# A change to a kernel

A Trainium2 kernel in raw Bass. Each change is traced through the code before it is run; then its result is given, and at the end why.

## The inputs

From the reference program:

~~~python
D_MODEL = 1024
BATCH = 1
SEQ = 1024
DEPTH = 1
DEC_BATCH = 8
DEC_SEQ = 16
PAST_LEN = 512
CHUNK = 64
RET_HEADS = 4
RET_DK = 128
RET_DV = 128
ROPE_BASE = 10000.0
ATT_HEADS = 4
ATT_HEAD_DIM = 128
IDX_HEADS = 8
IDX_DIM = 64
TOPK_MAX = 256
Q_BLOCK = 128
NUM_BUCKETS = 32
MAX_DISTANCE = 128
N_GROUPS = 4
EXPERTS_PER_GROUP = 8
N_EXPERTS = N_GROUPS * EXPERTS_PER_GROUP
TOP_E = 2
D_EXPERT = 256
ROW_BLOCK = 128
EPS = 1e-6
NEG_INF = -1e30
RET_WIDTH = RET_HEADS * RET_DV
ATT_WIDTH = ATT_HEADS * ATT_HEAD_DIM
MIX_WIDTH = RET_WIDTH + ATT_WIDTH
PROJ_SIZES = (RET_HEADS * RET_DK, RET_HEADS * RET_DK, RET_WIDTH, RET_WIDTH, ATT_WIDTH, ATT_WIDTH, ATT_WIDTH, IDX_HEADS * IDX_DIM, IDX_DIM, IDX_HEADS)
N_PROJ = 2 * RET_HEADS * RET_DK + 2 * RET_WIDTH + 3 * ATT_WIDTH + IDX_HEADS * IDX_DIM + IDX_DIM + IDX_HEADS
kernel_name = 'hybrid_retention_dsa_hmoe_stream'
_drawn_inputs = setup_inputs
def setup_inputs(seed: int = 0) -> dict:
    key = jax.random.key(seed)
    ks = jax.random.split(key, 20)
    f32 = jnp.float32
    def nrm(k, shape, scale):
        return jax.random.normal(k, shape, f32) * scale
    return {
        'x_prompt': nrm(ks[0], (BATCH, SEQ, D_MODEL), 1.0),
        'x_sample': nrm(ks[1], (DEC_BATCH, DEC_SEQ, D_MODEL), 1.0),
        'cache_attn_k': nrm(ks[2], (DEPTH, DEC_BATCH, PAST_LEN, ATT_HEADS, ATT_HEAD_DIM), 1.0),
        'cache_attn_v': nrm(ks[3], (DEPTH, DEC_BATCH, PAST_LEN, ATT_HEADS, ATT_HEAD_DIM), 1.0),
        'cache_idx_k': nrm(ks[4], (DEPTH, DEC_BATCH, PAST_LEN, IDX_DIM), 1.0),
        'state_ret': nrm(ks[5], (DEPTH, DEC_BATCH, RET_HEADS, RET_DK, RET_DV), 1.0),
        'rel_bias': nrm(ks[6], (NUM_BUCKETS, ATT_HEADS), 0.1),
        'g_mix': 1.0 + nrm(ks[7], (DEPTH, D_MODEL), 0.01),
        'w_in': nrm(ks[8], (DEPTH, D_MODEL, N_PROJ), D_MODEL ** -0.5),
        'g_ret': 1.0 + nrm(ks[9], (DEPTH, RET_WIDTH), 0.01),
        'w_out': nrm(ks[10], (DEPTH, MIX_WIDTH, D_MODEL), MIX_WIDTH ** -0.5),
        'g_ffn': 1.0 + nrm(ks[11], (DEPTH, D_MODEL), 0.01),
        'w_group': nrm(ks[12], (DEPTH, D_MODEL, N_GROUPS), D_MODEL ** -0.5),
        'b_group': nrm(ks[13], (DEPTH, N_GROUPS), 0.01),
        'w_expert_router': nrm(ks[14], (DEPTH, D_MODEL, N_GROUPS, EXPERTS_PER_GROUP), D_MODEL ** -0.5),
        'b_expert_router': nrm(ks[15], (DEPTH, N_GROUPS, EXPERTS_PER_GROUP), 0.01),
        'w_gate': nrm(ks[16], (DEPTH, N_EXPERTS, D_MODEL, D_EXPERT), D_MODEL ** -0.5),
        'w_up': nrm(ks[17], (DEPTH, N_EXPERTS, D_MODEL, D_EXPERT), D_MODEL ** -0.5),
        'w_down': nrm(ks[18], (DEPTH, N_EXPERTS, D_EXPERT, D_MODEL), D_EXPERT ** -0.5),
        'g_final': 1.0 + nrm(ks[19], (D_MODEL,), 0.01),
    }
def setup_inputs(seed=0):
    import zlib
    import numpy as np
    out = dict(_drawn_inputs(seed))
    spreads = {}
    factors = {'rel_bias': 4.443,
     'b_group': 5.485,
     'b_expert_router': 11.05,
     'g_final': 181.986,
     'g_ret': 4.652,
     'g_ffn': 2.695}
    for name, (base, spread) in spreads.items():
        noise = np.random.default_rng([zlib.crc32(name.encode()), seed]).standard_normal(out[name].shape)
        drawn = base * np.exp(spread * noise) if base else spread * noise
        out[name] = __import__('jax').numpy.asarray(drawn.astype(out[name].dtype))
    for name, factor in factors.items():
        out[name] = (out[name] * factor).astype(out[name].dtype)
    return out
~~~

## The kernel

This version passes the check below. Parts that the changes do not touch are left out, as marked.

~~~python
import math
from contextlib import ExitStack
import numpy as np
import concourse.bass as bass
from concourse import mybir
F32 = mybir.dt.float32
I32 = mybir.dt.int32
F32R = mybir.dt.float32r
ALU = mybir.AluOpType
ACT = mybir.ActivationFunctionType
AX = mybir.AxisListType.X
P = 128
D = 1024
# ... lines 14 to 16 left out
T = TP + 1
# ... lines 18 to 22 left out
NG, EPG = 4, 8
NE = NG * EPG
DE = 256
NOVER = 17
NBLK = NE + NOVER
EPS = 1e-6
NEG = -1e30
# ... lines 30 to 32 left out
SCORES = [P * (b + 1) for b in range(FIRST_B, TP)] + [PAST + P]
NSC = len(SCORES)
WORDS = 53200
EXPERT_W = 2 * KD * DE + 2 * D
HEAD_W = 2 * P + 6
BY_DVE, BY_ACT = (0, 1, 2), (3, 4, 5, 6)
# ... lines 39 to 43 left out
def decays():
    return (1.0 - np.exp2(-5.0 - np.arange(RH))).astype(np.float64)
def const_table():
    i = np.arange(P)
    blk = (i[None, :] // NS) == (i[:, None] // NS)
    parts = {
        "ident": np.eye(P),
        "rows_b": (i[:, None] // NS) == np.arange(NB)[None, :],
        "same": blk,
        "other": np.where(blk, 0, NEG),
        "rep16": (i[:, None] < NS) & ((i[None, :] % NS) == i[:, None]),
        "thr_sign": np.tile([SCORES[j] - 2 * topk(j) + 1.5 for j in BY_ACT], (P, 1)),
        "before": i[:, None] < i[None, :],
        "ones": np.ones((P, P)),
# ... lines 58 to 64 stand in the diff
    at, n = {}, 0
    for k, a in parts.items():
        at[k] = (n, n + a.shape[1])
        n += a.shape[1]
    return np.concatenate([a.astype(np.float32) for a in parts.values()], 1), at
def head_tables():
    i = np.arange(P)
# ... lines 72 to 74 left out
    return np.concatenate([np.concatenate([
        np.where(dif >= 0, kd * x ** -(i[:, None] + 1.0), 0),
        np.where((dif >= 0) & blk, kd * x ** -(i[:, None] % NS + 1.0), 0),
        np.stack([kd * x ** (P - 1.0 - i), kd * x ** (NS - 1.0 - i % NS), x ** (i + 1.0), x ** (i % NS + 1.0),
                  np.full(P, x ** P), np.full(P, x ** NS)], 1)], 1) for x in decays()], 1).astype(np.float32)
def rotary_tables():
    half = P // 2
    inv = np.float32(10000.0) ** (-np.arange(half, dtype=np.float32) / np.float32(half))
    pos = np.concatenate([np.arange(SEQ), np.tile(PAST + np.arange(NS), NB)]).astype(np.float32)
    ang = (pos[:, None] * inv[None, :]).astype(np.float32).astype(np.float64)
    cos, sin = np.cos(ang), np.concatenate([-np.sin(ang), np.sin(ang)], 1)
    return [np.ascontiguousarray(a.reshape(T, P, -1).transpose(1, 0, 2)).astype(np.float32) for a in (cos, sin)]
def bucket_onehot():
    rel = np.arange(-255, 128)
    nb = BUCKETS // 2
    exact = nb // 2
    n = np.abs(rel)
    nf = np.maximum(n, 1).astype(np.float32)
    far = exact + (np.log(nf / np.float32(exact)) / np.float32(math.log(MAXDIST / exact)) * np.float32(nb - exact)).astype(np.int32)
    b = np.where(rel > 0, nb, 0) + np.where(n < exact, n, np.minimum(far, nb - 1))
    return np.pad((b[None, :] == np.arange(BUCKETS)[:, None]).astype(np.float32), ((0, 0), (0, 1)))
CONST, CAT = const_table()
LATE = CAT["before"][0]
# ... lines 98 to 100 left out
def build(nc, i_, o_):
    ctx = ExitStack()
    with ctx:
# ... lines 104 to 106 left out
        def bank(n, start=0, width=512):
            return psum[:, 512 * n + start:512 * n + start + width]
        def sem(name):
            return ctx.enter_context(nc.semaphore(name))
        top, places = [0], []
        def place(at, words, pattern=None, dtype=F32, **kw):
            places.append(at)
            a = nc.alloc_sbuf_tensor_at(f"place{len(places)}", [P, words], dtype, offset=arena_at + 4 * at, align_bytes=4)[:, :]
            return a.rearrange(pattern, **kw) if pattern else a
        def take(words, pattern=None, **kw):
            top[0] += words
            return place(top[0] - words, words, pattern, **kw)
        def take_rounded(words, pattern=None, **kw):
            return take(words, pattern, dtype=F32R, **kw)
# ... lines 121 to 124 left out
        def C(name):
            start, end = CAT[name]
            return cst[:, start:end] if start < LATE else cst_late[:, start - LATE:end - LATE]
# ... lines 128 to 145 left out
        mark_hi = top[0]
        top[0] = mark_mix
# ... lines 148 to 154 left out
        top[0] = mark_hi
# ... lines 156 to 160 left out
        top[0] = mark_hi + KD * 648
# ... lines 162 to 176 left out
        top[0] = mark_mix + 4 * NTOK + KD * 512
        qkT = [take(2 * P) for _ in range(2)]
        assert top[0] <= mark
        top[0] = mark_hi
        w_hi, w_lo = (take_rounded(KD * 512, "p (k n) -> p k n", k=KD) for _ in range(2))
# ... lines 182 to 194 left out
        w4_first = place(mark_mix + 4 * NTOK, KD * 384, "p (k n) -> p k n", k=KD)
        top[0] = mark_hi
        w4_hi, w4_lo = (take_rounded(KD * 384, "p (k n) -> p k n", k=KD) for _ in range(2))
        w4_raw = place(mark_hi + KD * 384, KD * 384, "p (k n) -> p k n", k=KD)
# ... lines 199 to 203 left out
        prob = [take(D) for _ in range(2)]
        probT_at = top[0]
        probT = [take(D, "p (s q) -> p s q", s=8) for _ in range(2)]
# ... lines 207 to 209 left out
        tie_count = [place(probT_at + D * n, D) for n in range(2)]
        last_reached = [place(probT_at + sum(SCORES[:j]) // 4, n // 4).bitcast(mybir.dt.uint8) for j, n in enumerate(SCORES)]
        w_out = place(mark_h, 8 * D, "p (c n) -> p c n", c=8)
        w_out_lo = place(mark_h, 8 * D, "p (c n) -> p c n", F32R, c=8)
        g_ffn = place(mark_h + 8 * D, D)
# ... lines 215 to 223 stand in the diff
        slots = take(2 * T, "p (j t) -> p j t", j=2).bitcast(I32)
        gates = take(2 * T, "p (j t) -> p j t", j=2)
        block_frames = take(NBLK).bitcast(I32)
        over_meta = take(NOVER + 1).bitcast(I32)
        mark_route = top[0]
        h2 = [take(D) for _ in range(2)]
        h2T = [take(D, "p (k n) -> p k n", k=KD) for _ in range(2)]
        mix_hi = [take_rounded(D, "p (c n) -> p c n", c=8) for _ in range(2)]
        w_route = take(KD * 36, "p (k n) -> p k n", k=KD)
        b_route = take(36)
# ... lines 234 to 249 stand in the diff
        w_dn = [place(a + 2 * KD * DE, 2 * D, "p (k n) -> p k n", k=2) for a in w_up_at]
        top[0] = mark_route
        x_rows = [take(D) for _ in range(2)]
        xT = [take(D, "p (k n) -> p k n", k=KD) for _ in range(2)]
        silu6, hid = ([take(DE) for _ in range(2)] for _ in range(2))
        hidT = [take(DE, "p (k n) -> p k n", k=2) for _ in range(2)]
        y_rows = [take(D) for _ in range(2)]
        frames_now = [take(1).bitcast(I32) for _ in range(2)]
        top[0] = mark_h
        y_in = [[take(D) for _ in range(2)] for _ in range(2)]
        out_rows, sq7 = ([take(D) for _ in range(2)] for _ in range(2))
        g_final = take(D)
        ssq7, rstd7 = take(T), take(T)
        assert top[0] <= mark
        back_to(mark)
        consts_in = sem("consts_in")
        x_landed = [sem(f"x_landed{n}") for n in range(3)]
        w_idx_in, small_in = sem("w_idx_in"), sem("small_in")
        ssq_done, ms_done, rstd_done, h_done, tr_done, hT_done = (sem(n) for n in ("ssq_done", "ms_done", "rstd_done", "h_done", "tr_done", "hT_done"))
        proj1_done, proj1_read = sem("proj1_done"), sem("proj1_read")
        pool_set, zeroed = sem("pool_set"), sem("zeroed")
        bias_ps, bias_vec_done, bias_out, bias_in = sem("bias_ps"), sem("bias_vec_done"), sem("bias_out"), sem("bias_in")
        both_same, both_cross, iq_zero_done = sem("both_same"), sem("both_cross"), sem("iq_zero_done")
        idx_out = sem("idx_out")
        idx_done, relu_done, acc_done = sem("idx_done"), sem("relu_done"), sem("acc_done")
        dve = sem("dve")
        low_done, hi_done, lo_done = sem("low_done"), sem("hi_done"), sem("lo_done")
        pair_in = [sem(f"pair_in{n}") for n in range(2)]
        w_raw_in, w_hi_done, w_lo_done = sem("w_raw_in"), sem("w_hi_done"), sem("w_lo_done")
        rot_in, head_in = sem("rot_in"), [sem(f"head_in{n}") for n in range(2)]
        pivot_done, signs_done, search_done, ret_done = (sem(n) for n in (
            "pivot_done", "signs_done", "search_done", "ret_done"))
        (proj_done, proj_rot, proj_copied, rot_done, kdec_done, vzero_done, qzero_done, gate_done, qkT_ps, qkT_done,
         sc_ps, sc_done, o_ps, o_done, u_ps, state_done, var_done, sd_done, on_done, mix_ps, mix_done) = (sem(n) for n in (
            "proj_done", "proj_rot", "proj_copied", "rot_done", "kdec_done", "vzero_done", "qzero_done", "gate_done", "qkT_ps", "qkT_done",
            "sc_ps", "sc_done", "o_ps", "o_done", "u_ps", "state_done", "var_done", "sd_done", "on_done", "mix_ps", "mix_done"))
        s_old_in, s_new_out, state_out, s_new_done = sem("s_old_in"), sem("s_new_out"), sem("state_out"), sem("s_new_done")
        silu_done = sem("silu_done")
# ... lines 288 to 294 left out
        expert_out = nc.dram_tensor("expert_out", (NBLK * P, D), F32).ap()
        h2_dram = nc.dram_tensor("normed_frames", (NTOK, D), F32).ap()
# ... lines 297 to 304 left out
        def key_tiles(b):
            return b + 1 if b < TP else 5
        def groups_before(i):
            return sum(GROUPS[:i])
# ... lines 309 to 314 stand in the diff
        def stand(engine):
            engine.sem_inc(stood, 1)
        def after(engine, semaphore, value):
            if not isinstance(value, int) or value > 0:
# ... lines 319 to 327 left out
        class Order:
            def __init__(self):
                self.base, self.n = 0, 0
            def link(self, v, instruction):
# ... lines 332 to 334 left out
        stood = sem("stood")
        w_att_in, kv_out, v_used = (sem(n) for n in ("w_att_in", "kv_out", "v_used"))
        cache_in = [sem(f"cache_in{n}") for n in range(RING)]
        kth_add, masks_done = sem("kth_add"), sem("masks_done")
        (pj_done, pj_read, kt_ps, kt_done, qz4_done, lg_ps, lm_done, nb_done, ex_done, rs_done, pn_done, tp_ps, tp_read, ov_ps, ov_read,
         kc_ps, kc_done) = (sem(n) for n in ("pj_done", "pj_read", "kt_ps", "kt_done", "qz4_done", "lg_ps", "lm_done", "nb_done",
# ... lines 341 to 346 stand in the diff
        y_out = [sem(f"y_out{n}") for n in range(2)]
        now_done, x6_ps, xT_done, gu_ps, silu6_done, hid_done, hid_ps, hidT_done, dn_ps, y_act, y_dve = (sem(n) for n in (
            "now_done", "x6_ps", "xT_done", "gu_ps", "silu6_done", "hid_done", "hid_ps", "hidT_done", "dn_ps", "y_act", "y_dve"))
        w_over_in, x_over_in, over_out = sem("w_over_in"), sem("x_over_in"), sem("over_out")
        g_final_in, x2_done, ssq7_done, ms7_done, rstd7_done, out_done = (sem(n) for n in (
            "g_final_in", "x2_done", "ssq7_done", "ms7_done", "rstd7_done", "out_done"))
        y7_in = [sem(f"y7_in{n}") for n in range(2)]
        y7_out = [sem(f"y7_out{n}") for n in range(2)]
        w_out_in, route_in = sem("w_out_in"), sem("route_in")
        h2_out = [sem(f"h2_out{n}") for n in range(2)]
        (wo_ps, x1_done, ssq5_done, ms5_done, rstd5_done, h2_done, h2tr_ps, h2T_done, rt_ps, rt_done) = (sem(n) for n in (
            "wo_ps", "x1_done", "ssq5_done", "ms5_done", "rstd5_done", "h2_done", "h2tr_ps", "h2T_done", "rt_ps", "rt_done"))
        block = ctx.enter_context(nc.Block())
        @block.sync
        def _(sp):
# ... lines 362 to 366 left out
            for t in range(8):
# ... lines 368 to 370 left out
                if t == 2:
                    for to, c0, n in ((0, COL["iq"], 512), (512, COL["ik"], ID), (576, COL["ik"], ID + IH)):
                        sp.dma_start(w_idx[:, :, to:to + n], w_in[:, :, c0:c0 + n]).then_inc(w_idx_in, 16)
# ... lines 374 to 386 left out
            def load_attention_weights(h, to):
                for m, n in enumerate(("aq", "ak", "av")):
                    sp.dma_start(to[:, :, m * P:(m + 1) * P], w_in[:, :, COL[n] + h * P:COL[n] + (h + 1) * P]).then_inc(w_att_in, 16)
# ... lines 390 to 393 left out
            sp.dma_start(bias_dram, bias_vec[0:AH, :].unsqueeze(1).broadcast_to([AH, P, 3 * P])).then_inc(bias_out, 16)
# ... lines 395 to 407 left out
            sp.dma_start(expert_out[NE * P:, :].rearrange("(n p) d -> p n d", p=P),
                         v_zero.rearrange("p b c -> p (b c)").unsqueeze(1).broadcast_to([P, NOVER, D])).then_inc(fill_out, 16)
# ... lines 410 to 462 left out
            sp.dma_start(w_route[:, :, 0:NG], i_["w_group"][0].rearrange("(p k) n -> p k n", k=KD)).then_inc(route_in, 16)
            sp.dma_start(w_route[:, :, NG:], i_["w_expert_router"][0].rearrange("(p k) g e -> p k (g e)", k=KD)).then_inc(route_in, 16)
            sp.dma_start(cst_late, i_["const"][:, LATE:]).then_inc(route_in, 16)
            sp.dma_start(b_route[:, 0:NG], i_["b_group"][0:1, :].partition_broadcast(P).rearrange("p a n -> p (a n)")).then_inc(route_in, 16)
            sp.dma_start(b_route[:, NG:], i_["b_expert_router"][0:1].rearrange("a g e -> a (g e)").partition_broadcast(P).rearrange("p a n -> p (a n)")).then_inc(route_in, 16)
# ... lines 468 to 472 left out
                sp.dma_start(h2_dram[t * P:(t + 1) * P, :], h2[t % 2]).then_inc(h2_out[t % 2], 16)
            def load_expert(e, m, landed):
                sp.dma_start(w_gu[m][:, 0], i_["w_gate"][0, e].rearrange("(p k) n -> p k n", k=KD)).then_inc(landed, 16)
                sp.dma_start(w_gu[m][:, 1], i_["w_up"][0, e].rearrange("(p k) n -> p k n", k=KD)).then_inc(landed, 16)
                sp.dma_start(w_dn[m], i_["w_down"][0, e].rearrange("(p k) n -> p k n", k=2)).then_inc(landed, 16)
            sp.wait_ge(wo_ps, T)
            sp.wait_ge(h2_done, T)
            for e in range(4):
                load_expert(e, e, w6_in[e])
            def store(e, m):
                sp.wait_ge(y_act, e + 1)
                sp.wait_ge(y_dve, e + 1)
                stand(sp)
                sp.dma_start(expert_out[bass.ts(e, P), :], y_rows[m % 2]).then_inc(y_out[m % 2], 16)
            with sp.Fori(1, NE // 4) as q:
                for m in range(4):
# ... lines 489 to 492 left out
                    sp.dma_start(w_gu[m][:, 0], w_g.rearrange("a (p k) n -> p (a k) n", k=KD)).then_inc(w6_in[m], 16)
                    sp.dma_start(w_gu[m][:, 1], w_u.rearrange("a (p k) n -> p (a k) n", k=KD)).then_inc(w6_in[m], 16)
                    sp.dma_start(w_dn[m], w_d.rearrange("a (p k) n -> p (a k) n", k=2)).then_inc(w6_in[m], 16)
# ... lines 496 to 498 left out
            n_over = sp.value_load(over_meta[0:1, NOVER:NOVER + 1], min_val=0, max_val=NOVER)
            with sp.Fori(0, NOVER) as i:
                with sp.If(i < n_over):
# ... lines 502 to 511 left out
                    sp.dma_start(expert_out[bass.ts(i + NE, P), :], y_rows[0]).then_inc(over_out, 16)
# ... lines 513 to 522 left out
        def _(pool):
# ... lines 524 to 526 left out
            def move_lows(n):
                tiles = query_tiles(n)
                for c in range(4):
# ... lines 530 to 532 left out
                    pool.dma_start(iq_pair[64:128, tiles[0]:tiles[-1] + 1, 2 * c, :], low[0:64]).then_inc(pair_in[c % 2], 16)
                    pool.dma_start(iq_pair[0:64, tiles[0]:tiles[-1] + 1, 2 * c + 1, :], low[64:128]).then_inc(pair_in[c % 2], 16)
# ... lines 535 to 541 left out
            for k in range(KD):
                pool.tensor_tensor(hT_lo[:, k, :], hT[:, k, :], hT_hi[:, k, :], ALU.subtract).then_inc(lo_done, 1)
# ... lines 544 to 550 left out
            with pool.Fori(0, RH // 2) as pair:
                for x in range(2 * T + 1):
                    n, t, m, b = 2 * T * pair + x, x % T, x // T, x % 2
                    if x < 2 * T:
# ... lines 555 to 557 left out
                        pool.tensor_tensor(qk_rot[b], qk_c[b], qk_s[b], ALU.add).then_inc(rot_done, 1)
# ... lines 559 to 567 left out
                        if t == TP:
# ... lines 569 to 573 left out
                            pool.tensor_tensor(v_zero, v_rows[b].unsqueeze(1).broadcast_to([P, NB, P]),
                                               C("rows_b").unsqueeze(2).broadcast_to([P, NB, P]), ALU.mult).then_inc(vzero_done, 1)
# ... lines 576 to 579 left out
            pool.tensor_tensor(pivot, kth_bits, neg_i, ALU.add).then_inc(kth_add, 1)
            pool.wait_ge(search_done, 3)
            pool.tensor_tensor(stays, kth_bits, stays, ALU.add).then_inc(kth_add, 1)
# ... lines 583 to 609 left out
            def fetch(t):
                if t >= 2:
                    pool.wait_ge(x2_done, 2 * (t - 1))
                for j in range(2):
                    pool.indirect_dma_start(y_in[j][t % 2], None, expert_out, bass.IndirectOffsetOnAxis(ap=slots[:, j, t:t + 1], axis=0)).then_inc(y7_in[t % 2], 16)
# ... lines 615 to 621 left out
        def _(act):
# ... lines 623 to 627 left out
            def projected(n):
                tiles = query_tiles(n)
                for c in range(5):
                    g = 5 * n + c
                    act.wait_ge(proj1_done, g + 1)
                    if c < 4:
                        if n == 2:
                            nc.scalar.copy(iqT_s[:, c, :], bank(4 + g % 4, 2 * P, P))
                        got = bank(4 + g % 4, 0, P * len(tiles)).rearrange("p (j c) -> p j c", j=len(tiles))
# ... lines 637 to 729 left out
            def attention(h, w_from, last_head=False):
# ... lines 731 to 735 left out
                for g in range(12):
                    act.wait_ge(pj_done, 12 * h + g + 1)
                    to = aqT[:, 384 * g:384 * g + 384] if g < 3 else akv[:, g - 3, :]
                    nc.scalar.copy(to, bank(g % 4, 0, 384 if g < 3 else 2 * P)).then_inc(pj_read, 1)
# ... lines 740 to 748 left out
                for i in range(T + 1):
                    if i < 4:
                        cached_columns(2 * i)
                    if i < T:
                        act.wait_ge(nb_done, T * h + i + 1)
                        w = P * key_tiles(ORDER[i])
                        nc.scalar.activation(prob[i % 2][:, 0:w], prob[i % 2][:, 0:w], ACT.Exp,
# ... lines 756 to 779 left out
            for t in range(T + 1):
# ... lines 781 to 786 left out
                if t + 2 < T:
                    high_mix(t + 2)
                if t >= 1:
                    act.wait_ge(h2tr_ps, t)
# ... lines 791 to 800 stand in the diff
                nc.scalar.copy(xT[m % 2], bank(2, 0, D).rearrange("p (k n) -> p k n", k=KD)).then_inc(xT_done, 1)
            def gate_silu(e, m):
                act.wait_ge(gu_ps, e + 1)
                after(act, hid_done, e - 1)
# ... lines 805 to 824 left out
            n_over = act.value_load(over_meta[0:1, NOVER:NOVER + 1], min_val=0, max_val=NOVER)
            with act.Fori(0, NOVER) as i:
# ... lines 827 to 836 left out
        def _(v):
            order = Order()
            v.wait_ge(consts_in, 32)
            def norm(t):
                v.wait_ge(ssq_done, t + 1)
                nc.vector.tensor_scalar(ssq[:, t:t + 1], ssq[:, t:t + 1], 1.0 / D, EPS, ALU.mult, ALU.add).then_inc(ms_done, 1)
# ... lines 843 to 846 left out
            def columns(t):
                v.wait_ge(tr_done, t + 1)
                for m in range(2):
                    nc.vector.tensor_tensor(hT[:, 4 * m:4 * m + 4, t * P:(t + 1) * P],
                                            bank(2 * (t % 2) + m).rearrange("p (k n) -> p k n", k=4),
                                            g_mix[:, 4 * m:4 * m + 4].unsqueeze(2).broadcast_to([P, 4, P]), ALU.mult).then_inc(hT_done, 1)
            def lows(n):
                tiles = query_tiles(n)
                for c in range(5):
                    g = 5 * n + c
                    v.wait_ge(proj1_read, g + 1)
                    if c < 4:
# ... lines 859 to 861 left out
                        got = bank(4 + g % 4, 0, P * len(tiles)).rearrange("p (j c) -> p j c", j=len(tiles))
# ... lines 863 to 900 left out
            nc.vector.tensor_scalar(bias_vec[0:AH, :], bank(4, 0, 384)[0:AH, :], bank(4, 0, 1)[0:AH, :], P ** 0.5,
                                    ALU.subtract, ALU.mult).then_inc(bias_vec_done, 1)
            v.wait_ge(proj1_read, 15 + T)
            order.link(v, nc.vector.tensor_scalar(iw, ik_rows[:, :, ID:ID + IH], IH ** -0.5, None, ALU.mult))
            for u, (j, h) in enumerate(passes):
# ... lines 906 to 911 left out
                else:
                    v.wait_ge(acc_done, u)
                    nc.vector.scalar_tensor_tensor(sc, relu[u % 2][:, 0:n], w, sc, ALU.mult, ALU.add).then_inc(acc_done, 1)
# ... lines 915 to 954 left out
            with v.Fori(0, RH // 2) as pair:
                order.base = before + LINKS_PER_PAIR * pair
                for step in range(2 * T + 2):
# ... lines 958 to 984 left out
                    if step in (0, T):
                        for c in range(4):
                            v.wait_ge(w_hi_done, 8 * pair + 4 * (step // T) + c + 1)
                            nc.vector.tensor_tensor(w_lo[:, 2 * c:2 * c + 2, :], w_raw[:, 2 * c:2 * c + 2, :],
                                                    w_hi[:, 2 * c:2 * c + 2, :].bitcast(F32), ALU.subtract).then_inc(w_lo_done, 1)
                    if searches:
                        count_above(BY_DVE[:2])
                    if step >= 2:
# ... lines 993 to 999 left out
                        elif t < TP:
                            v.wait_ge(state_done, 2 * TP * pair + TP * m + t)
                            nc.vector.scalar_tensor_tensor(state[b], state[1 - b], cdec[m][:, 0:1],
                                                           bank(2, 0, P), ALU.mult, ALU.add).then_inc(state_done, 1)
                        else:
                            v.wait_ge(s_old_in, 32 * pair + 16 * m + 16)
                            nc.vector.scalar_tensor_tensor(s_old.rearrange("p b c -> p (b c)"), s_old.rearrange("p b c -> p (b c)"),
                                                           cdec[m][:, 1:2], bank(2, 0, NB * P), ALU.mult, ALU.add).then_inc(s_new_done, 1)
# ... lines 1008 to 1013 left out
                        nc.vector.tensor_scalar(inv_sd[b][:, 0:1], mv[b][:, 1:2], EPS, None, ALU.add).then_inc(var_done, 1)
# ... lines 1015 to 1034 left out
            def low_weights(h, w_from):
                for c in range(4):
                    v.wait_ge(w_hi_done, 4 * RH + 4 * h + c + 1)
                    nc.vector.tensor_tensor(w4_lo[:, 2 * c:2 * c + 2, :], w_from[:, 2 * c:2 * c + 2, :],
                                            w4_hi[:, 2 * c:2 * c + 2, :].bitcast(F32), ALU.subtract).then_inc(w_lo_done, 1)
# ... lines 1040 to 1062 left out
            def attention(h, first=False, last_head=False):
# ... lines 1064 to 1070 left out
                for i in range(T + 2):
                    if i < T:
# ... lines 1073 to 1078 left out
                        nc.vector.tensor_tensor_reduce(prob[i % 2][:, 0:w], logit_banks(b), mask(b), 1.0, -3e38, ALU.add, ALU.max,
# ... lines 1080 to 1082 left out
                    if i >= 2:
                        b = ORDER[i - 2]
                        v.wait_ge(ov_ps, T * h + i - 1)
                        nc.vector.tensor_scalar(mixT[:, bass.ds(h + RH, 1), b * P:(b + 1) * P], bank(7, 0, P).unsqueeze(1), 1.0, None,
                                                ALU.mult).then_inc(ov_read, 1)
                    if i < T:
                        v.wait_ge(ex_done, T * h + i + 1)
                        nc.vector.reciprocal(inv_sum[i % 2], row_sum[i % 2]).then_inc(rs_done, 1)
                        v.wait_ge(rs_done, T * h + i + 1)
                        nc.vector.tensor_scalar(prob[i % 2][:, 0:w], prob[i % 2][:, 0:w], inv_sum[i % 2], None, ALU.mult).then_inc(pn_done, 1)
                    if last_head and i >= 3:
                        c = i - 3
                        v.wait_ge(w_hi_done, 4 * RH + 4 * AH + c + 1)
                        nc.vector.tensor_tensor(w_out_lo[:, c, :], w_out[:, c, :], w_out_hi[:, c, :].bitcast(F32), ALU.subtract).then_inc(w_lo_done, 1)
# ... lines 1097 to 1102 left out
            v.wait_ge(kv_out, 64 * AH)
            def low_mix(t):
                v.wait_ge(mix_hi_done, t + 1)
                nc.vector.tensor_tensor(mixT_lo[:, :, t * P:(t + 1) * P], mixT[:, :, t * P:(t + 1) * P], mix_hi[t % 2].bitcast(F32),
# ... lines 1107 to 1112 stand in the diff
                    n = t // 3
                    v.wait_ge(x_landed[n], 48 + (32 if n == 2 else 16))
                    nc.vector.tensor_tensor(x1[:, t, :], bank(2 * (t % 2), 0, D), x1[:, t, :], ALU.add).then_inc(x1_done, 1)
                    if t + 2 < T:
                        low_mix(t + 2)
                    v.wait_ge(ssq5_done, t + 1)
                    nc.vector.tensor_scalar(ssq5[:, t:t + 1], ssq5[:, t:t + 1], 1.0 / D, EPS, ALU.mult, ALU.add).then_inc(ms5_done, 1)
# ... lines 1120 to 1123 left out
                    nc.vector.scalar_tensor_tensor(h2[t % 2], x1[:, t, :], rstd5[:, t:t + 1], g_ffn, ALU.mult, ALU.mult).then_inc(h2_done, 1)
                if t >= 2:
                    s = t - 2
                    if s == 0:
# ... lines 1128 to 1204 stand in the diff
            L(v, nc.vector.tensor_copy(over_meta[:, NOVER:NOVER + 1], e_incl[:, NE - 1:NE]))
            v.wait_ge(frames_ps, 1)
            nc.vector.tensor_copy(block_frames, bank(6, 0, NBLK)).then_inc(frames_done, 1)
            def hidden_columns(e, m):
# ... lines 1209 to 1215 left out
            def rows_out(e, m, free):
# ... lines 1217 to 1219 left out
                nc.vector.tensor_scalar(y_rows[m % 2][:, 512:D], bank(7), 1.0, None, ALU.mult).then_inc(y_dve, 1)
# ... lines 1221 to 1224 left out
            def step(e, q, m):
                first = isinstance(e, int) and e == 0
                if not first:
                    hidden_columns(e - 1, m - 1)
                hidden(e, m)
                if not first:
# ... lines 1231 to 1234 left out
            n_over = v.value_load(over_meta[0:1, NOVER:NOVER + 1], min_val=0, max_val=NOVER)
            with v.Fori(0, NOVER) as i:
# ... lines 1237 to 1241 left out
            for t in range(T + 1):
                if t < T:
                    v.wait_ge(y7_in[t % 2], 32 * (t // 2 + 1))
                    for j in range(2):
                        nc.vector.scalar_tensor_tensor(x1[:, t, :], y_in[j][t % 2], gates[:, j, t:t + 1], x1[:, t, :], ALU.mult, ALU.add).then_inc(x2_done, 1)
# ... lines 1247 to 1253 left out
                if t < T:
                    v.wait_ge(ssq7_done, t + 1)
                    nc.vector.tensor_scalar(ssq7[:, t:t + 1], ssq7[:, t:t + 1], 1.0 / D, EPS, ALU.mult, ALU.add).then_inc(ms7_done, 1)
        @block.tensor
        def _(pe):
# ... lines 1259 to 1301 left out
            for u, (j, h) in enumerate(passes):
# ... lines 1303 to 1305 left out
                to = 2 * (u % 2)
# ... lines 1307 to 1389 left out
            with pe.Fori(0, AH) as h:
# ... lines 1391 to 1424 left out
                def logits(b):
# ... lines 1426 to 1431 left out
                    for c in range(0, (b + 1) * P, 512):
                        end = min(c + 512, (b + 1) * P)
# ... lines 1434 to 1474 left out
                for i in range(T + 2):
# ... lines 1476 to 1487 left out
                    if i < 4:
                        turn_cached(2 * i + 1)
                    if i >= 2:
                        values(i - 2)
# ... lines 1492 to 1497 stand in the diff
                    if t >= 2:
                        pe.wait_ge(x1_done, t - 1)
                    pe.wait_ge(mix_lo_done, t + 1)
                    for m in range(2):
                        for c in range(8):
                            if t == m == 0:
                                pe.wait_ge(w_lo_done, 4 * RH + 4 * AH + c + 1)
                            cols, to = slice(512 * m, 512 * m + 512), bank(2 * (t % 2) + m)
                            nc.tensor.matmul(to, mix_hi[t % 2][:, c, :], w_out_hi[:, c, cols], start=c == 0, stop=False)
                            nc.tensor.matmul(to, mix_hi[t % 2][:, c, :], w_out_lo[:, c, cols], start=False, stop=False)
                            last = nc.tensor.matmul(to, mixT_lo[:, c, t * P:(t + 1) * P], w_out_hi[:, c, cols], start=False, stop=c == 7)
# ... lines 1509 to 1517 left out
                if t >= 2:
                    s = t - 2
                    if s:
                        pe.wait_ge(rt_done, s)
                    else:
                        pe.wait_ge(route_in, 80)
                    pe.wait_ge(h2T_done, s + 1)
# ... lines 1525 to 1538 stand in the diff
                after(pe, xT_done, e)
                for k in range(KD):
                    last = nc.tensor.transpose(bank(2, k * P, P), x_rows[m % 2].rearrange("p (d k) -> p k d", k=KD)[:, k, :], ident)
                last.then_inc(x6_ps, 1)
            def gate_up(e, m, slot, between=None):
# ... lines 1544 to 1566 left out
            def step(e, q, m):
# ... lines 1568 to 1570 left out
                pe.wait_ge(w6_in[m], 48 * q + 48)
# ... lines 1572 to 1603 left out
~~~

## The check

Each version is built for the chip and then run in the instruction-level simulator with its race detector on. The run must end, and the outputs must be finite and agree with the reference within bounds. A version can fail by a data race, a semaphore race, a deadlock, NaN or inf, wrong values, a read of memory that it has not written, or a refusal by the build. The simulator fills memory that was never written with NaN and refuses most reads of bytes that still belong to an earlier tile.

## Change 1, to the kernel above

~~~diff
--- before.py
+++ after.py
@@ -58,7 +58,7 @@
         "rev_g": np.tile(NG - np.arange(NG), (P, 1)),
         "rev_e": np.tile(NE - np.arange(NE), (P, 1)),
         "thr": np.tile(P * (1.0 + np.arange(8)), (P, 1)),
-        "blocks": np.tile(np.arange(NBLK), (P, 1)),
+        "blocks": np.tile(np.arange(NBLK + 1), (P, 1)),
         "column": np.tile(i, (P, 1)),
         "frame": i[:, None] + P * np.arange(T)[None, :],
     }
@@ -215,9 +215,15 @@
         mixT_lo = place(mark_mix, 8 * NTOK, "p (c n) -> p c n", F32R, c=8)
         top[0] = mark
         w_out_hi = take_rounded(8 * D, "p (c n) -> p c n", c=8)
+        e_try, picked, picked_pe = (take(T * NE, "p (t n) -> p t n", t=T) for _ in range(3))
+        assert top[0] <= mark_hi
         top[0] = mark + EXPERT_W
-        t_e = [take(T * NE, "p (t n) -> p t n", t=T) for _ in range(7)]
-        at_block = take(2 * T * NBLK, "p (j t n) -> p j t n", j=2, t=T)
+        t_thr = take(NE * 8, "p (e n) -> p e n", e=NE)
+        t_blk = take(NOVER * NE, "p (b e) -> p b e", b=NOVER)
+        at_block = take_rounded(2 * T * (NBLK + 1), "p (j t n) -> p j t n", j=2, t=T)
+        def at_row(j, t):
+            tile, c = divmod(T * j + t, 8)
+            return mixT_lo[:, c, tile * P:(tile + 1) * P]
         assert top[0] <= mark_hi, (top[0], mark_hi)
         top[0] = mark_hi
         x1 = take(T * D, "p (t d) -> p t d", t=T)
@@ -234,16 +240,16 @@
         cst_late = take(CONST.shape[1] - LATE)
         route = take(T * 36, "p (t n) -> p t n", t=T)
         ssq5, rstd5 = take(T), take(T)
-        t_small = [take(T) for _ in range(16)]
+        t_small = [take(T) for _ in range(9)]
+        top_logit, first, rank, main, beyond = (take(2 * T, "p (j t) -> p j t", j=2) for _ in range(5))
         t_g = [take(T * NG, "p (t n) -> p t n", t=T) for _ in range(5)]
         picks = take((T + 1) * NE, "p (t n) -> p t n", t=T + 1)
         e_cnt, e_blk, e_incl, e_base = (take(NE) for _ in range(4))
-        t_thr = take(NE * 8, "p (e n) -> p e n", e=NE)
-        t_blk = take(NOVER * NE, "p (b e) -> p b e", b=NOVER)
-        slot_bits = take(4 * T, "p (m j t) -> p m j t", m=2, j=2).bitcast(I32)
+        e_left = take(T * NE, "p (t n) -> p t n", t=T)
+        hot, weighed = (take(2 * T * NE, "p (j t n) -> p j t n", j=2, t=T) for _ in range(2))
+        row_bits, block_bits = (take(2 * T, "p (j t) -> p j t", j=2).bitcast(I32) for _ in range(2))
         slots_f, slot_row, slot_block = (take(2 * T, "p (j t) -> p j t", j=2) for _ in range(3))
         back_to(mark)
-        at_row = [place(mark_route + 2 * D + n * T * P, T * P, "p (t n) -> p t n", t=T) for n in range(2)]
         w_up_at = [mark_h + EXPERT_W * n for n in range(3)] + [mark]
         assert mark_h + 3 * EXPERT_W <= mark
         w_gu = [place(a, 2 * KD * DE, "p (m k n) -> p m k n", m=2, k=KD) for a in w_up_at]
@@ -309,6 +315,7 @@
         def logit_banks(b, start=0, width=None):
             return bank(3 if b == TP else 2 * (b % 2), start, width or P * key_tiles(b))
         GROUPS_PER_HEAD = sum(GROUPS)
+        PARTS = ((0, 4), (4, 7), (7, T))
         TURNED = (5, 4)
         def mask(b):
             return mask_small[b] if b < FIRST_B else score[b - FIRST_B]
@@ -341,6 +348,7 @@
                                             "ex_done", "rs_done", "pn_done", "tp_ps", "tp_read", "ov_ps", "ov_read", "kc_ps", "kc_done"))
         lg8, fill_out = sem("lg8"), sem("fill_out")
         exp_ready, exp_done, picks_done, rank_ps, slots_done = (sem(n) for n in ("exp_ready", "exp_done", "picks_done", "rank_ps", "slots_done"))
+        rows_done = sem("rows_done")
         mix_hi_done, mix_lo_done, frames_ps, frames_done = (sem(n) for n in ("mix_hi_done", "mix_lo_done", "frames_ps", "frames_done"))
         w6_in = [sem(f"w6_in{n}") for n in range(4)]
         x6_in = [sem(f"x6_in{n}") for n in range(2)]
@@ -791,10 +799,12 @@
                     if t >= 3:
                         act.wait_ge(rt_ps, t - 2)
                     nc.scalar.copy(h2T[(t - 1) % 2], bank(4, 0, D).rearrange("p (k n) -> p k n", k=KD)).then_inc(h2T_done, 1)
-            act.wait_ge(exp_ready, 1)
-            nc.scalar.activation(t_g[1], t_g[0], ACT.Exp).then_inc(exp_done, 1)
-            act.wait_ge(exp_ready, 2)
-            nc.scalar.activation(t_small[6], t_small[5], ACT.Exp).then_inc(exp_done, 1)
+                for x, (start, end) in enumerate(PARTS):
+                    if t == min(end + 1, T):
+                        act.wait_ge(exp_ready, 2 * x + 1)
+                        nc.scalar.activation(t_g[1][:, start:end], t_g[0][:, start:end], ACT.Exp).then_inc(exp_done, 1)
+                        act.wait_ge(exp_ready, 2 * x + 2)
+                        nc.scalar.activation(t_small[6][:, start:end], t_small[5][:, start:end], ACT.Exp).then_inc(exp_done, 1)
             def turn_in(e, m):
                 act.wait_ge(x6_ps, e + 1)
                 after(act, gu_ps, e - 1)
@@ -1107,6 +1117,65 @@
                                         ALU.subtract).then_inc(mix_lo_done, 1)
             low_mix(0)
             low_mix(1)
+            L = order.link
+            tt, ts = nc.vector.tensor_tensor, nc.vector.tensor_scalar
+            g_max, g_sum, g_inv, p_top, g_first, gap, ex, denom, share = t_small
+            def choose(x, start, end):
+                n, tiles = end - start, slice(start, end)
+                def wide(a, width):
+                    return a.unsqueeze(2).broadcast_to([P, n, width])
+                def each(a, width):
+                    return a.unsqueeze(1).broadcast_to([P, n, width])
+                v.wait_ge(rt_done, end)
+                if x == 0:
+                    L(v, nc.vector.memset(picks[:, 0, :], 0.0))
+                g_log, e_log = route[:, tiles, 0:NG], route[:, tiles, NG:]
+                L(v, nc.vector.reduce_max(g_max[:, tiles], g_log, AX))
+                tt(t_g[0][:, tiles], g_log, wide(g_max[:, tiles], NG), ALU.subtract).then_inc(exp_ready, 1)
+                v.wait_ge(exp_done, 2 * x + 1)
+                L(v, nc.vector.reduce_sum(g_sum[:, tiles], t_g[1][:, tiles], AX))
+                L(v, nc.vector.reciprocal(g_inv[:, tiles], g_sum[:, tiles]))
+                L(v, tt(t_g[2][:, tiles], t_g[1][:, tiles], wide(g_inv[:, tiles], NG), ALU.mult))
+                L(v, nc.vector.reduce_max(p_top[:, tiles], t_g[2][:, tiles], AX))
+                L(v, tt(t_g[3][:, tiles], t_g[2][:, tiles], wide(p_top[:, tiles], NG), ALU.is_equal))
+                L(v, tt(t_g[3][:, tiles], t_g[3][:, tiles], each(C("rev_g"), NG), ALU.mult))
+                L(v, nc.vector.reduce_max(g_first[:, tiles], t_g[3][:, tiles], AX))
+                L(v, tt(t_g[4][:, tiles], each(C("rev_g"), NG), wide(g_first[:, tiles], NG), ALU.is_equal))
+                L(v, ts(t_g[4][:, tiles], t_g[4][:, tiles], 1.0, -NEG, ALU.subtract, ALU.mult))
+                L(v, tt(e_left[:, tiles].rearrange("p t (g e) -> p t g e", g=NG), e_log.rearrange("p t (g e) -> p t g e", g=NG),
+                        t_g[4][:, tiles].unsqueeze(3).broadcast_to([P, n, NG, EPG]), ALU.add))
+                for j in range(2):
+                    L(v, nc.vector.reduce_max(top_logit[:, j, tiles], e_left[:, tiles], AX))
+                    L(v, tt(e_try[:, tiles], e_left[:, tiles], wide(top_logit[:, j, tiles], NE), ALU.is_equal))
+                    L(v, tt(e_try[:, tiles], e_try[:, tiles], each(C("rev_e"), NE), ALU.mult))
+                    L(v, nc.vector.reduce_max(first[:, j, tiles], e_try[:, tiles], AX))
+                    L(v, tt(hot[:, j, tiles], each(C("rev_e"), NE), wide(first[:, j, tiles], NE), ALU.is_equal))
+                    if j == 0:
+                        L(v, nc.vector.scalar_tensor_tensor(e_left[:, tiles], hot[:, 0, tiles], 2 * NEG, e_left[:, tiles], ALU.mult, ALU.add))
+                tt(gap[:, tiles], top_logit[:, 1, tiles], top_logit[:, 0, tiles], ALU.subtract).then_inc(exp_ready, 1)
+                L(v, tt(picked[:, tiles], hot[:, 0, tiles], hot[:, 1, tiles], ALU.add))
+                for t in range(start, end):
+                    L(v, tt(picks[:, t + 1, :], picks[:, t, :], picked[:, t, :], ALU.add))
+                nc.vector.tensor_copy(picked_pe[:, tiles], picked[:, tiles]).then_inc(picks_done, 1)
+                L(v, ts(main[:, :, tiles], first[:, :, tiles], -float(P), float(P * NE), ALU.mult, ALU.add))
+                v.wait_ge(exp_done, 2 * x + 2)
+                L(v, ts(denom[:, tiles], ex[:, tiles], 1.0, None, ALU.add))
+                L(v, nc.vector.reciprocal(share[:, tiles], denom[:, tiles]))
+                L(v, tt(gates[:, 0, tiles], share[:, tiles], p_top[:, tiles], ALU.mult))
+                L(v, tt(gates[:, 1, tiles], gates[:, 0, tiles], ex[:, tiles], ALU.mult))
+            def ranks(x, start, end):
+                n, tiles = end - start, slice(start, end)
+                v.wait_ge(rank_ps, x + 1)
+                got = bank(7, start * NE, n * NE).rearrange("p (t n) -> p t n", t=n).unsqueeze(1).broadcast_to([P, 2, n, NE])
+                L(v, tt(weighed[:, :, tiles], hot[:, :, tiles], got, ALU.mult))
+                L(v, nc.vector.reduce_sum(rank[:, :, tiles], weighed[:, :, tiles], AX))
+                L(v, nc.vector.tensor_copy(row_bits[:, :, tiles], rank[:, :, tiles]))
+                L(v, ts(row_bits[:, :, tiles], row_bits[:, :, tiles], P - 1, None, ALU.bitwise_and))
+                L(v, nc.vector.tensor_copy(slot_row[:, :, tiles], row_bits[:, :, tiles]))
+                for j in range(2):
+                    for t in range(start, end):
+                        last = ts(at_row(j, t), C("column"), slot_row[:, j, t:t + 1], C("frame")[:, t:t + 1], ALU.is_equal, ALU.mult)
+                last.then_inc(rows_done, 1)
             for t in range(T + 2):
                 if t < T:
                     v.wait_ge(wo_ps, t + 1)
@@ -1128,77 +1197,31 @@
                         v.wait_ge(route_in, 80)
                     v.wait_ge(rt_ps, s + 1)
                     nc.vector.tensor_tensor(route[:, s, :], bank(6, 0, 36), b_route, ALU.add).then_inc(rt_done, 1)
-            def wide(a, n):
-                return a.unsqueeze(2).broadcast_to([P, T, n])
-            def each(a, n):
-                return a.unsqueeze(1).broadcast_to([P, T, n])
-            L = order.link
-            tt, ts = nc.vector.tensor_tensor, nc.vector.tensor_scalar
-            g_log, e_log = route[:, :, 0:NG], route[:, :, NG:]
-            g_max, g_sum, g_inv, p_top, g_first, gap, ex, denom, share = t_small[0:9]
-            v.wait_ge(rt_done, T)
-            L(v, nc.vector.reduce_max(g_max, g_log, AX))
-            tt(t_g[0], g_log, wide(g_max, NG), ALU.subtract).then_inc(exp_ready, 1)
-            v.wait_ge(exp_done, 1)
-            L(v, nc.vector.reduce_sum(g_sum, t_g[1], AX))
-            L(v, nc.vector.reciprocal(g_inv, g_sum))
-            L(v, tt(t_g[2], t_g[1], wide(g_inv, NG), ALU.mult))
-            L(v, nc.vector.reduce_max(p_top, t_g[2], AX))
-            L(v, tt(t_g[3], t_g[2], wide(p_top, NG), ALU.is_equal))
-            L(v, tt(t_g[3], t_g[3], each(C("rev_g"), NG), ALU.mult))
-            L(v, nc.vector.reduce_max(g_first, t_g[3], AX))
-            L(v, tt(t_g[4], each(C("rev_g"), NG), wide(g_first, NG), ALU.is_equal))
-            L(v, ts(t_g[4], t_g[4], 1.0, -NEG, ALU.subtract, ALU.mult))
-            L(v, tt(t_e[0].rearrange("p t (g e) -> p t g e", g=NG), e_log.rearrange("p t (g e) -> p t g e", g=NG),
-                    t_g[4].unsqueeze(3).broadcast_to([P, T, NG, EPG]), ALU.add))
-            tops, firsts, hots = (t_small[9], t_small[10]), (t_small[11], t_small[12]), (t_e[1], t_e[2])
-            for j in range(2):
-                L(v, nc.vector.reduce_max(tops[j], t_e[0], AX))
-                L(v, tt(t_e[3], t_e[0], wide(tops[j], NE), ALU.is_equal))
-                L(v, tt(t_e[3], t_e[3], each(C("rev_e"), NE), ALU.mult))
-                L(v, nc.vector.reduce_max(firsts[j], t_e[3], AX))
-                L(v, tt(hots[j], each(C("rev_e"), NE), wide(firsts[j], NE), ALU.is_equal))
-                if j == 0:
-                    L(v, nc.vector.scalar_tensor_tensor(t_e[0], hots[0], 2 * NEG, t_e[0], ALU.mult, ALU.add))
-            tt(gap, tops[1], tops[0], ALU.subtract).then_inc(exp_ready, 1)
-            L(v, tt(t_e[4], hots[0], hots[1], ALU.add))
-            L(v, nc.vector.memset(picks[:, 0, :], 0.0))
-            for t in range(T):
-                L(v, tt(picks[:, t + 1, :], picks[:, t, :], t_e[4][:, t, :], ALU.add))
-            nc.vector.tensor_copy(t_e[5], t_e[4]).then_inc(picks_done, 1)
-            v.wait_ge(exp_done, 2)
-            L(v, ts(denom, ex, 1.0, None, ALU.add))
-            L(v, nc.vector.reciprocal(share, denom))
-            L(v, tt(gates[:, 0, :], share, p_top, ALU.mult))
-            L(v, tt(gates[:, 1, :], gates[:, 0, :], ex, ALU.mult))
-            v.wait_ge(rank_ps, 1)
+                    for x, (start, end) in enumerate(PARTS):
+                        if s == end - 1:
+                            choose(x, start, end)
+                            if end == T:
+                                ranks(x, start, end)
+                        if s == end < T:
+                            ranks(x, start, end)
+            v.wait_ge(rank_ps, len(PARTS))
             L(v, nc.vector.tensor_copy(e_cnt, bank(5, 0, NE)))
             L(v, tt(t_thr, e_cnt.unsqueeze(2).broadcast_to([P, NE, 8]), C("thr").unsqueeze(1).broadcast_to([P, NE, 8]), ALU.is_gt))
             L(v, nc.vector.reduce_sum(e_blk, t_thr, AX))
             L(v, nc.vector.tensor_tensor_scan(e_incl, e_blk, e_blk, 0.0, ALU.add, ALU.max))
             L(v, tt(e_base, e_incl, e_blk, ALU.subtract))
             L(v, ts(e_base, e_base, float(NE - 1), float(P), ALU.add, ALU.mult))
-            rank, beyond, main = t_small[13], t_small[14], t_small[15]
-            for j in range(2):
-                L(v, tt(t_e[6], hots[j], bank(7, 0, T * NE).rearrange("p (t n) -> p t n", t=T), ALU.mult))
-                L(v, nc.vector.reduce_sum(rank, t_e[6], AX))
-                L(v, tt(t_e[6], hots[j], each(e_base, NE), ALU.mult))
-                L(v, nc.vector.reduce_sum(beyond, t_e[6], AX))
-                L(v, ts(main, firsts[j], -float(P), float(P * NE), ALU.mult, ALU.add))
-                L(v, tt(beyond, beyond, main, ALU.subtract))
-                L(v, nc.vector.scalar_tensor_tensor(beyond, rank, float(P), beyond, ALU.is_ge, ALU.mult))
-                L(v, tt(main, main, rank, ALU.add))
-                L(v, tt(slots_f[:, j, :], main, beyond, ALU.add))
+            L(v, tt(weighed, hot, e_base.unsqueeze(1).unsqueeze(1).broadcast_to([P, 2, T, NE]), ALU.mult))
+            L(v, nc.vector.reduce_sum(beyond, weighed, AX))
+            L(v, tt(beyond, beyond, main, ALU.subtract))
+            L(v, nc.vector.scalar_tensor_tensor(beyond, rank, float(P), beyond, ALU.is_ge, ALU.mult))
+            L(v, tt(slots_f, main, rank, ALU.add))
+            L(v, tt(slots_f, slots_f, beyond, ALU.add))
             L(v, nc.vector.tensor_copy(slots, slots_f))
-            L(v, ts(slot_bits[:, 0], slots, P - 1, None, ALU.bitwise_and))
-            L(v, ts(slot_bits[:, 1], slots, P.bit_length() - 1, None, ALU.logical_shift_right))
-            nc.vector.tensor_copy(slot_row, slot_bits[:, 0])
-            L(v, nc.vector.tensor_copy(slot_block, slot_bits[:, 1]))
-            blocks_of_all = C("blocks").unsqueeze(1).unsqueeze(1).broadcast_to([P, 2, T, NBLK])
-            L(v, tt(at_block, slot_block.unsqueeze(3).broadcast_to([P, 2, T, NBLK]), blocks_of_all, ALU.is_equal))
-            for j in range(2):
-                tt(at_block[:, j], at_block[:, j], wide(C("frame"), NBLK), ALU.mult)
-                tt(at_row[j], wide(slot_row[:, j, :], P), each(C("column"), P), ALU.is_equal).then_inc(slots_done, 1)
+            L(v, ts(block_bits, slots, P.bit_length() - 1, None, ALU.logical_shift_right))
+            L(v, nc.vector.tensor_copy(slot_block, block_bits))
+            tt(at_block, slot_block.unsqueeze(3).broadcast_to([P, 2, T, NBLK + 1]),
+               C("blocks").unsqueeze(1).unsqueeze(1).broadcast_to([P, 2, T, NBLK + 1]), ALU.is_equal).then_inc(slots_done, 1)
             L(v, tt(t_blk, e_incl.unsqueeze(1).broadcast_to([P, NOVER, NE]), C("blocks")[:, 0:NOVER].unsqueeze(2).broadcast_to([P, NOVER, NE]), ALU.is_le))
             L(v, nc.vector.reduce_sum(t_thr.rearrange("p e n -> p (e n)")[:, 0:NOVER], t_blk, AX))
             L(v, ts(over_meta[:, 0:NOVER], t_thr.rearrange("p e n -> p (e n)")[:, 0:NOVER], float(NE - 1), None, ALU.min))
@@ -1492,6 +1515,14 @@
                     if i < 4:
                         cached_logits(2 * i)
             pe.wait_ge(w_out_in, 32)
+            def expert_ranks(x, start, end):
+                pe.wait_ge(picks_done, x + 1)
+                to = bank(7, start * NE, (end - start) * NE)
+                nc.tensor.matmul(to, C("before"), picked_pe[:, start:end, :], start=True, stop=False)
+                last = nc.tensor.matmul(to, C("ones"), picks[:, start:end, :], start=False, stop=True)
+                if end == T:
+                    last = nc.tensor.matmul(bank(5, 0, NE), C("ones"), picks[:, T, :], start=True, stop=True)
+                last.then_inc(rank_ps, 1)
             pe.wait_ge(ov_read, T * AH)
             for t in range(T + 2):
                 if t < T:
@@ -1525,14 +1556,15 @@
                     for k in range(KD):
                         last = nc.tensor.matmul(bank(6, 0, 36), h2T[s % 2][:, k, :], w_route[:, k, :], start=k == 0, stop=k == KD - 1)
                     last.then_inc(rt_ps, 1)
-            pe.wait_ge(picks_done, 1)
-            nc.tensor.matmul(bank(7, 0, T * NE), C("before"), t_e[5], start=True, stop=False)
-            nc.tensor.matmul(bank(7, 0, T * NE), C("ones"), picks[:, 0:T, :], start=False, stop=True)
-            nc.tensor.matmul(bank(5, 0, NE), C("ones"), picks[:, T, :], start=True, stop=True).then_inc(rank_ps, 1)
+                    for x, (start, end) in enumerate(PARTS):
+                        if s == end < T:
+                            expert_ranks(x, start, end)
+            expert_ranks(len(PARTS) - 1, *PARTS[-1])
+            pe.wait_ge(rows_done, len(PARTS))
+            pe.wait_ge(slots_done, 1)
             for j in range(2):
-                pe.wait_ge(slots_done, j + 1)
                 for t in range(T):
-                    last = nc.tensor.matmul(bank(6, 0, NBLK), at_row[j][:, t, :], at_block[:, j, t, :], start=j == t == 0, stop=j == 1 and t == T - 1)
+                    last = nc.tensor.matmul(bank(6, 0, NBLK + 1), at_row(j, t), at_block[:, j, t, :], start=j == t == 0, stop=j == 1 and t == T - 1)
             last.then_inc(frames_ps, 1)
             def turn_rows(e, m, landed, value):
                 pe.wait_ge(landed, value)
~~~

### Trace

1. The diff in order.
- `"blocks"` grows from NBLK = 49 to 50 columns.
- `e_try, picked, picked_pe` (288 words each) go behind `w_out_hi`. `t_thr`, `t_blk` and a rounded `at_block` (900 words) go at `mark + EXPERT_W`.
- `at_row(j, t)` becomes a 128-column piece of `mixT_lo`; the old `at_row` at `mark_route + 2 * D` goes away.
- The small tiles are renamed and resized.
- `PARTS` = (0,4), (4,7), (7,9). `rows_done` is new.
- ACT runs its two Exps per part inside the t loop.
- DVE gets `choose` and `ranks` per part, with a shorter tail.
- PE gets `expert_ranks` per part (banks 7 and 5). The frames matmul on bank 6 is 50 wide and waits on `rows_done` and `slots_done`.

2. Waits between ACT, DVE and PE for part 0. DVE calls `choose(0, 0, 4)` at s = 3, t = 5, and it waits `rt_done` 4. PE gives route 3 in its own t = 5, after `h2T_done` 4 from ACT's t = 4. ACT waits `exp_ready` 1 at t = min(5, 9) = 5, after its h2T copy in that trip. DVE then gets `exp_done` 1 and 2. PE calls `expert_ranks(0, 0, 4)` at s = 4, t = 6, where `picks_done` 1 is already due, and DVE's `ranks(0)` at t = 6 waits `rank_ps` 1. No cycle shows.

3. Part 1: `choose` at DVE t = 8 (s = 6), ACT at t = 8, PE ranks at t = 9 (s = 7), DVE `ranks` at t = 9. Part 2: `choose` and `ranks` at DVE t = 10, ACT at t = 9 after h2T copy 8, PE after the loop with `picks_done` 3. `exp_ready` and `exp_done` run 1 to 6 and `rank_ps` runs 1 to 3. `rows_done` reaches 3 and `slots_done` 1, equal to PE's waits. Nothing hangs on the printed lines.

4. Bank 7: can PE write part 1 while DVE reads part 0? PE needs `picks_done` 2, which DVE raises in `choose(1)` at t = 8, behind `ranks(0)` at t = 6. The read of `got` there is linked by `L(...)`. The same order holds for part 2: `ranks(1)` at t = 9, `choose(2)` at t = 10. Each start=True clears the whole bank's written bits, but the earlier group is finished and already read, so no sum is lost. Bank 5 takes the counts after `h2T_done` 9 has been passed for route 8. Both close.

5. Operands. `weighed` takes one input from PSUM, which VectorE allows. `ts(at_row(j, t), C("column"), slot_row..., C("frame")...)` has two fp32 [P, 1] scalars, of one dtype. Both operands of the frames matmul are now F32R, 128 and 50 columns wide, within one bank. Column 49 of `at_block` compares with block 49, and `block_frames` copies only 49 columns. `exp` output `t_small[6]` is `ex` in the nine-name unpacking. No illegal operand is visible.

6. First writers. `picks[:, 0]` is memset at x == 0 and `picks[:, t + 1]` follows per tile. `main` is written in `choose`, while `rank` and `row_bits` are written in `ranks`. `e_try` to `picked_pe` occupy mark + 8192 to mark + 9056, behind `w_out_hi` and past expert 3's 6144 words at `mark`. `t_thr`, `t_blk` and `at_block` sit at mark + 6144 to 7844, over `w_out_hi`, but are first written after `rank_ps` 3, when PE has issued and completed the output projection. These are sound.

7. `at_row` against the output projection: index T*j + t runs 0..17, so tile is 0, 1 or 2 and c is 0..7. Part 0 at DVE t = 6 writes indices 0..3 (tile 0) and 9..12 (tile 1). PE's reads of `mixT_lo` tiles 0 to 2 finish by `wo_ps` 3, and DVE has waited `wo_ps` 7. `low_mix(8)` at t = 6 touches tile 8 only. This use is ordered.

8. Who else owns those bytes later? Experts 0, 1, 2 load at `mark_h + EXPERT_W * n`, EXPERT_W = 4096 + 2048 = 6144, thus covering mark_h to mark_h + 18432. `mixT_lo` is at `mark_mix`, 8 * 1152 = 9216 words. The line defining `mark_mix` is left out, so its place must be bounded from printed ones.

9. `qkT` ends at mark_mix + 4608 + 4096 + 512 = mark_mix + 9216, and is asserted to be ≤ `mark`. So `mixT_lo` lies wholly below `mark`. `w_out_lo` plus `g_ffn` fill mark_h to mark_h + 9216 while `mixT_lo` is live, so `mark_mix` is at least mark_h + 9216 or at most mark_h - 9216.

10. Test the lower case with space. From `mark_hi`:
- x1 9216, with slots, gates, block_frames and over_meta 103.
- h2, h2T and mix_hi 6144, w_route and b_route 324.
- late constants 128+128+4+32+8+50+128+9 = 487, route 324.
- the rest 18+81+90+180+320+128+288+1152+36+54 = 2347.
The sum is 18945. `mark_hi - mark` is at least 9056 and `mark - mark_h` at least 18432. With 9216 more below `mark_h` the total is 55649, above WORDS = 53200. The lower case is out.

11. Upper case: could `mark_mix` be past the experts, at mark_h + 18432 or later? Then mark - mark_h ≥ 27648, and 27648 + 9056 + 18945 = 55649 again, too large. So `mark_mix` is inside the expert range; at the tight fit it is mark_h + 9216, where expert 1 reaches 3072 words into it and expert 2 covers the other 6144.

12. Is the load ordered with `at_row`? SP does `sp.wait_ge(wo_ps, T)`, `sp.wait_ge(h2_done, T)`, then `load_expert(e, e, w6_in[e])` for e = 0..3. `h2_done` 9 comes at DVE t = 8. `ranks(1)` writes `at_row` at t = 9 and `ranks(2)` at t = 10. PE reads all 18 pieces only after `rows_done` 3 and `slots_done` 1. Neither `rows_done` nor `frames_ps` stands before SP's loads, and no wait on `w6_in` stands before the DVE writes or the frames matmuls.

13. Could a piece escape by address? At the tight fit, index 7 (tile 0, c = 7) is at mark_mix + 8064 to 8192, which is mark_h + 17280 onward, inside expert 2. Part 2 writes it at t = 10 while the DMA may be landing. Pieces with c = 0 are in expert 1. The old `at_row` lay above `mark_route`, outside these loads; the move created the conflict.

14. Weighing: build, waits, banks and operands show no earlier fault. The expert loads write bytes that DVE writes and PE reads as `at_row`, with no semaphore between them, on every schedule. Wrong frame numbers or corrupt weights would be the consequence, but the race detector should meet the unordered DMA and DVE accesses first. The forecast is a data race in SBUF.

Verdict before the run: it fails with a data race (chance of passing: 5 in 100).

### Result

The version read memory that it had not written, or went out of bounds.

~~~text
RuntimeError: Attempt to read data for sbuf tensor place147_195 (id: 153) accessed memory that's potentially conflicting with
  - place205_253 (line 114, 
~~~

## Trying a fix

Step 12 found it. Counting printed allocations from `mixT_lo` as place147 makes place205, 58 later, `w_gu[1]`; the 147 is likely, and the message is cut. Loads 1 and 2 need `frames_ps`; loads 0 and 3 miss `at_row`, so they can stay early.

~~~diff
--- before.py
+++ after.py
@@ -486,5 +486,7 @@
             sp.wait_ge(wo_ps, T)
             sp.wait_ge(h2_done, T)
-            for e in range(4):
+            for e in (0, 3, 1, 2):
+                if e == 1:
+                    sp.wait_ge(frames_ps, 1)
                 load_expert(e, e, w6_in[e])
             def store(e, m):
~~~

`frames_ps` rises on the last frames matmul, which stands after `rows_done` 3 and `slots_done` 1, so every write and read of `at_row` precedes loads 1 and 2. No printed producer of `frames_ps` waits for an expert load, and each `w6_in` keeps its own count, so the reordering changes no total. What remains is a fault hidden behind this one, such as an ordering or value slip in the split routing; passing is likely. Chance of passing: 83 in 100.

The patched version passed the check.

The run confirms that the refused read is gone once loads 1 and 2 wait for `frames_ps`; it does not prove that `place147` is `mixT_lo`, which the try calls likely, and the patched version was not run on a chip. The patch cures the fault. It gives up the overlap of loads 1 and 2 with the end of routing, while loads 0 and 3 keep theirs. The split into `PARTS` stays whole.

## Why change 1 failed

The deciding rule comes from the stated check: most reads of bytes that now hold another tile's data are refused. A chip could be harmed too. The Trainium skill's page "Trainium Architecture — The Big Picture" states that engines synchronize only through semaphores, and its page "DMA: Bandwidth & Descriptors" that a DMA's wait is made by the issuing sequencer before dispatch. SP waits for no count that follows the frames matmuls before it issues loads 1 and 2, so frame numbers or weights can be corrupted (not run on a chip). Before change 1, `at_row` lay above `mark_route`, outside these loads.

The trace in hindsight. The overlap and the missing wait in steps 8 to 13 are the real cause. Step 14 chose the wrong symptom: "the race detector should meet the unordered DMA and DVE accesses first". That assumed, without checking, that the race report precedes the ownership check.

The trace never ran the rule on another tile's bytes over one piece. `at_row(0, 0)` is written by `ranks(0)` at t = 6 and not again. The expert 1 load becomes free to issue after `h2_done` 9, and PE reads the piece behind the whole slot chain. The load can therefore take the bytes over between write and read, which fits the reported form.

Step 13 worked out index 7, written late by part 2, where write and load compete. It only mentioned the c = 0 pieces in expert 1, although index 0 among them gives the clean order write, load, read. The line that defines `mark_mix` is left out: the printed bounds put `mixT_lo` among the bytes of the expert loads, but that index 0 lies in expert 1 holds at the tight fit of step 11, and the named tiles fit it.

To carry over. When a change moves a table into bytes that a later prefetch reuses, check that the prefetch is ordered after the table's last reader, not just after the old tile's. Follow one early-written piece through write, load and read, since that order decides whether the check reports a foreign tile's bytes.
